# A change to a kernel

A Trainium2 kernel in raw Bass for eight cores. Each change is traced through the code before it is run; then its result is given, and at the end why.

## The inputs

From the reference program:

~~~python
D_MODEL = 2048
BATCH = 1
SEQ = 512
DEPTH = 1
N_MEM = 256
HEAD_DIM = 128
GDN_HEADS = 8
SB_HEADS = 4
MEM_HEADS = 4
GDN_WIDTH = GDN_HEADS * HEAD_DIM
SB_WIDTH = SB_HEADS * HEAD_DIM
MEM_WIDTH = MEM_HEADS * HEAD_DIM
MIX_WIDTH = GDN_WIDTH + SB_WIDTH + MEM_WIDTH
IN_COLS = 4 * GDN_WIDTH + 2 * GDN_HEADS + 3 * SB_WIDTH + MEM_WIDTH
CONV_WIDTH = 4
GDN_CHUNK = 64
SB_BLOCK = 128
PEER_HEADS = 8
PEER_N_KEYS = 128
PEER_N_EXPERTS = PEER_N_KEYS * PEER_N_KEYS
PEER_TOPK = 16
PEER_D_HALF = 128
PEER_D_QUERY = 2 * PEER_D_HALF
PEER_TOKEN_BLOCK = 128
DEEPNORM_ALPHA = (2 * DEPTH) ** 0.25
DEEPNORM_BETA = (8 * DEPTH) ** -0.25
LN_EPS = 1e-5
RMS_EPS = 1e-6
kernel_name = 'hybrid_gdn_stickbreak_mem_peer_deepnorm'
_drawn_inputs = setup_inputs
def setup_inputs(seed: int = 0) -> dict:
    key = jax.random.key(seed)
    ks = jax.random.split(key, 32)
    f32 = jnp.float32
    L = DEPTH
    def nrm(k, shape, scale):
        return jax.random.normal(k, shape, f32) * scale
    def gain(k, shape):
        return 1.0 + 0.02 * jax.random.normal(k, shape, f32)
    def bias(k, shape):
        return 0.02 * jax.random.normal(k, shape, f32)
    dt = jnp.exp(jax.random.uniform(ks[6], (L, GDN_HEADS), f32, math.log(1e-3), math.log(1e-1)))
    return {
        'x': nrm(ks[0], (BATCH, SEQ, D_MODEL), 1.0),
        'mem': nrm(ks[1], (BATCH, N_MEM, D_MODEL), 1.0),
        'ln_emb_w': gain(ks[2], (D_MODEL,)),
        'ln_emb_b': bias(ks[3], (D_MODEL,)),
        'w_in': nrm(ks[4], (L, D_MODEL, IN_COLS), D_MODEL ** -0.5),
        'conv_w': nrm(ks[5], (L, CONV_WIDTH, 3 * GDN_WIDTH), CONV_WIDTH ** -0.5),
        'a_log': jnp.log(jax.random.uniform(ks[7], (L, GDN_HEADS), f32, 1.0, 16.0)),
        'dt_bias': dt + jnp.log(-jnp.expm1(-dt)),
        'gdn_norm_w': gain(ks[8], (L, HEAD_DIM)),
        'sb_norm_w': gain(ks[9], (L, SB_WIDTH)),
        'mem_norm_w': gain(ks[10], (L, MEM_WIDTH)),
        'ln_mem_w': gain(ks[11], (L, D_MODEL)),
        'ln_mem_b': bias(ks[12], (L, D_MODEL)),
        'w_mem_kv': nrm(ks[13], (L, D_MODEL, 2 * MEM_WIDTH), D_MODEL ** -0.5),
        'w_out': nrm(ks[14], (L, MIX_WIDTH, D_MODEL), MIX_WIDTH ** -0.5 * DEEPNORM_BETA),
        'ln1_w': gain(ks[15], (L, D_MODEL)),
        'ln1_b': bias(ks[16], (L, D_MODEL)),
        'peer_wq': nrm(ks[17], (L, D_MODEL, PEER_HEADS * PEER_D_QUERY), D_MODEL ** -0.5),
        'peer_keys1': nrm(ks[18], (L, PEER_N_KEYS, PEER_D_HALF), PEER_D_HALF ** -0.5),
        'peer_keys2': nrm(ks[19], (L, PEER_N_KEYS, PEER_D_HALF), PEER_D_HALF ** -0.5),
        'peer_u': nrm(ks[20], (L, PEER_N_EXPERTS, D_MODEL), D_MODEL ** -0.5),
        'peer_v': nrm(ks[21], (L, PEER_N_EXPERTS, D_MODEL), DEEPNORM_BETA),
        'ln2_w': gain(ks[22], (L, D_MODEL)),
        'ln2_b': bias(ks[23], (L, D_MODEL)),
    }
def setup_inputs(seed=0):
    import zlib
    import numpy as np
    out = dict(_drawn_inputs(seed))
    spreads = {}
    factors = {'gdn_norm_w': 3.017,
     'sb_norm_w': 3.048,
     'mem_norm_w': 2.969,
     'ln2_w': 2.826,
     'ln2_b': 2.879}
    for name, (base, spread) in spreads.items():
        noise = np.random.default_rng([zlib.crc32(name.encode()), seed]).standard_normal(out[name].shape)
        drawn = base * np.exp(spread * noise) if base else spread * noise
        out[name] = __import__('jax').numpy.asarray(drawn.astype(out[name].dtype))
    for name, factor in factors.items():
        out[name] = (out[name] * factor).astype(out[name].dtype)
    return out
~~~

## The kernel

This version passes the check below. Parts that the changes do not touch are left out, as marked.

~~~python
from contextlib import ExitStack, contextmanager
import numpy as np
import concourse.bass as bass
from concourse import mybir
F32 = mybir.dt.float32
F32R = mybir.dt.float32r
U32 = mybir.dt.uint32
ALU = mybir.AluOpType
ACT = mybir.ActivationFunctionType
AX_X = mybir.AxisListType.X
CORES = 8
P = 128
T = 512
OWN = T // CORES
# ... lines 15 to 17 left out
D = 2048
KD = D // P
M = 256
MB = M // P
GH, SH, MH = 8, 4, 4
HEADS = GH + SH + MH
# ... lines 24 to 26 left out
PH, KEYS, TOPK = 8, 128, 16
EXPERTS = KEYS * KEYS
HALVES = P // OWN
PICKS = TOPK // HALVES
STEPS = PH * PICKS
UNIT = 2048
COLS = 512
DB = D // COLS
KQ = UNIT // COLS
LN_EPS, RMS_EPS = 1e-5, 1e-6
ALPHA = 2.0 ** 0.25
SCALE = float(P) ** -0.5
# ... lines 39 to 45 stand in the diff
U_SQ, U_MQ, U_SK, U_SV = range(4)
U_Q, U_K, U_V, U_Z = range(4)
UNITS_MEM, UNITS_ATT, UNITS_GDN, UNITS_OUT, UNITS_Q = 2 * MH, 4 * SH, 4 * GH, DB * HEADS // KQ, 2 * PH
EARLY_HEADS = [*range(GH, HEADS), *range(GH - 1)]
# ... lines 50 to 56 stand in the diff
Q0 = OUT0 + UNITS_OUT
IS_SPLIT = [True] * UNITS_MEM + [u in (U_SK, U_SV) for _ in range(SH) for u in range(4)]
IS_SPLIT += [u in (U_K, U_V) for _ in range(GH) for u in range(4)]
# ... lines 60 to 72 stand in the diff
AHEAD = 31
FILLS = [[6] + [5] * 16 + [5] * 2 + [4] + [3, 4, 3, 4, 3, 4, 3] + [2, 2]] * (GH - 2)
FILLS += [[6] + [5] * 16 + [5] * 2 + [2] + [1] * 7 + [1, 0], [3] + [2] * 2 + [4, 5] * 7 + [4] * 2 + [4] + [3] * 7 + [0]]
SHARED, SHARE = range(2, UNITS_MEM), 1408
PLAIN_START = 6
def over_blocks(tile):
    return tile.unsqueeze(1).to_broadcast([P, TB, tile.shape[-1]])
def over_columns(col):
    return col.unsqueeze(2).to_broadcast([P, TB, P])
def blocks(tile):
    return tile.rearrange("p (b n) -> p b n", b=TB)
def twice(tile):
    return tile.unsqueeze(1).to_broadcast([P, HALVES, OWN])
class Chain:
    def __init__(self, eng, sem):
        self.eng, self.sem, self.n = eng, sem, 0
    def mark(self, ins):
        self.n += 1
        ins.then_inc(self.sem, 1)
    def wait(self):
        self.eng.wait_ge(self.sem, self.n)
# ... lines 94 to 99 left out
        ctx.semaphores = []
# ... lines 101 to 103 left out
def phase_semaphore(nc, ctx, name):
    ctx.semaphores.append(nc.alloc_semaphore(name))
    return ctx.semaphores[-1]
class Core:
    def __init__(self, nc, ctx, dram):
        self.nc, self.dram = nc, dram
        def sb(name, shape, dt=F32):
# ... lines 111 to 116 stand in the diff
        self.tri_ge = sb("tri_ge", [P, P])
        self.half_neg = sb("half_neg", [P, TB + 1])
# ... lines 119 to 146 stand in the diff
        if c < GDN0:
            return self.dram["w_att"][c - ATT0]
        if c < OUT0:
            return self.dram["w_gdn"][c - GDN0]
# ... lines 151 to 162 stand in the diff
    def wait_loaded(self, eng, c):
# ... lines 164 to 178 stand in the diff
    def split_lo(self, eng, c):
        hi, lo = self.parts(c)
        eng.wait_ge(self.s_hi, ORDER[c] + 1)
        cols = slice(0, SHARE if c in SHARED else UNIT)
        eng.tensor_tensor(lo[:, cols], self.slot(c)[:, cols], hi[:, cols].bitcast(F32), ALU.subtract).then_inc(self.s_lo, PIECES)
    def split_piece(self, eng, c, i):
        hi, lo = self.parts(c)
        cols = slice(i * PIECE, (i + 1) * PIECE)
        if i == 0:
            eng.wait_ge(self.s_hi, ORDER[c] + 1)
        eng.tensor_tensor(lo[:, cols], self.slot(c)[:, cols], hi[:, cols].bitcast(F32), ALU.subtract).then_inc(self.s_lo, 1)
    def split_rest(self, eng, c):
        hi, lo = self.parts(c)
        eng.wait_ge(self.s_hi, ORDER[c] + 1)
        eng.tensor_tensor(lo[:, SHARE:], self.slot(c)[:, SHARE:], hi[:, SHARE:].bitcast(F32), ALU.subtract).then_inc(self.s_rest, 1)
    def wait_split(self, eng, c):
        eng.wait_ge(self.s_lo, PIECES * (ORDER[c] + 1))
        if c in SHARED:
            eng.wait_ge(self.s_rest, SHARED.index(c) + 1)
    def project_split(self, pe, out, c, hi, lo, part=(0, SPLIT_MM)):
        w_hi, w_lo = self.parts(c)
        for m in range(*part):
# ... lines 201 to 206 left out
            if m == SPLIT_MM - 1:
                mm.then_inc(self.s_split_used, 1)
    def project_plain(self, pe, out, c, x, part=(0, PLAIN_MM)):
        for k in range(*part):
# ... lines 211 to 213 left out
            if k == PLAIN_MM - 1:
                mm.then_inc(self.s_plain_used, 1)
def constants(core):
    nc = core.nc
    with phase(nc) as ctx:
# ... lines 219 to 221 left out
        def _(pool):
# ... lines 223 to 239 left out
class LayerNorm:
# ... lines 241 to 243 left out
        self.core, self.slots = core, slots
# ... lines 245 to 254 left out
    def variance(self, dve, chain, n, rows=P):
        m = n % self.slots
        chain.link(dve.bn_aggr(self.mean_var[0:rows, m, :], self.stats[0:rows, m, :, :]))
        dve.tensor_scalar(self.var[0:rows, m, :], self.mean_var[0:rows, m, 1:2], LN_EPS, None, ALU.add).then_inc(self.s_var, 1)
    def power(self, pool, n, rows=P):
        m = n % self.slots
        pool.wait_ge(self.s_var, n + 1)
        pool.tensor_tensor(self.rstd[0:rows, m, :], self.var[0:rows, m, :], self.core.half_neg[0:rows, 0:1], ALU.pow).then_inc(self.s_rstd, 1)
    def shift_of(self, dve, n, rows=P):
        m = n % self.slots
        dve.wait_ge(self.s_rstd, n + 1)
        dve.scalar_tensor_tensor(out=self.shift[0:rows, m, :], in0=self.mean_var[0:rows, m, 0:1], scalar=-1.0,
                                 in1=self.rstd[0:rows, m, :], op0=ALU.mult, op1=ALU.mult).then_inc(self.s_shift, 1)
    def scale(self, act, n, out, x, rows=P):
        m = n % self.slots
        act.wait_ge(self.s_shift, n + 1)
        act.activation(out, x, ACT.Identity, scale=self.rstd[0:rows, m, :], bias=self.shift[0:rows, m, :]).then_inc(self.s_scaled, 1)
    def center(self, dve, out, x, weight, rows=P):
        dve.scalar_tensor_tensor(out=out, in0=x, scalar=self.mean_var[0:rows, 0, 0:1], in1=weight,
                                 op0=ALU.subtract, op1=ALU.mult).then_inc(self.s_scaled, 1)
    def finish(self, dve, n, x, bias, signal, rows=P):
# ... lines 276 to 278 left out
    def weigh(self, eng, n, x, weight):
        eng.wait_ge(self.s_scaled, n + 1)
        eng.tensor_tensor(x, x, weight, ALU.mult).then_inc(self.s_weighed, 1)
    def add_bias(self, eng, n, x, bias, signal):
        eng.wait_ge(self.s_weighed, n + 1)
        eng.tensor_tensor(x, x, bias, ALU.add).then_inc(signal, 1)
def embed(core):
    nc, dram = core.nc, core.dram
    tiles = [("mem", b) for b in range(MB)] + [("x", b) for b in range(TB)]
    OWN_TILE = len(tiles) - 1
    SLOTS, BANKS = 3, 4
    with phase(nc) as ctx:
        def sb(name, shape, dt=F32):
            return ctx.enter_context(nc.sbuf_tensor(name, shape, dt))
        def sem(name):
            return phase_semaphore(nc, ctx, "embed_" + name)
        mem_hi, mem_lo = sb("mem_hi", [P, KD, M], F32R), sb("mem_lo", [P, KD, M], F32R)
        rows = [core.raw[:, EARLY, :], core.raw[:, EARLY + 3, :], core.h1[:, :]]
# ... lines 297 to 303 left out
        s_row, s_kept = [sem(f"rows_loaded{r}") for r in range(SLOTS)], sem("own_rows_kept")
        s_normed, s_turned, s_t_hi, s_t_lo = sem("rows_normed"), sem("rows_turned"), sem("turned_hi"), sem("turned_lo")
# ... lines 306 to 314 left out
        def _(sp):
            def load_rows(n):
                kind, b = tiles[n]
                sp.dma_start(row(n), dram[kind][b * P:(b + 1) * P, :]).then_inc(s_row[n % SLOTS], 16)
            def load_params(tile, name, signal):
                sp.dma_start(tile, dram[name].partition_broadcast(P)).then_inc(signal, 16)
            sp.dma_start(mem_weight_row, dram["ln_mem_w"].unsqueeze(0)).then_inc(s_mem_weight, 16)
# ... lines 322 to 324 left out
            sp.dma_start(real[:, :], dram["real_rows"]).then_inc(s_real, 16)
# ... lines 326 to 330 left out
            sp.wait_ge(s_normed, MB)
            load_params(bias, "ln_emb_b", s_bias)
            for n in range(SLOTS, len(tiles)):
                sp.wait_ge(s_turned, 4 * (n - SLOTS + 1))
# ... lines 335 to 346 left out
        def _(pool):
# ... lines 348 to 361 left out
        def _(pe):
# ... lines 363 to 391 left out
        def slots(n, q):
            kind, b = tiles[n]
            hi, lo = (core.act_hi, core.act_lo) if kind == "x" else (mem_hi, mem_lo)
            return [a[:, 4 * q:4 * q + 4, b * P:(b + 1) * P] for a in (hi, lo)]
        @block.scalar
        def _(act):
# ... lines 398 to 425 left out
        def _(dve):
# ... lines 427 to 433 left out
            def low_parts(n):
                for q in range(4):
                    u = 4 * n + q
                    dve.wait_ge(s_t_hi, u + 1)
                    hi, lo = slots(n, q)
# ... lines 439 to 477 left out
def attention(core):
    nc, dram = core.nc, core.dram
    bank = core.bank
    with phase(nc) as ctx:
        def sb(name, shape, dt=F32):
            return ctx.enter_context(nc.sbuf_tensor(name, shape, dt))
        def sem(name):
            return phase_semaphore(nc, ctx, "attention_" + name)
# ... lines 486 to 493 left out
        before, not_before = sb("before", [P, OWN]), sb("not_before", [P, OWN])
# ... lines 495 to 524 left out
        def _(sp):
# ... lines 526 to 531 left out
        def _(pe):
# ... lines 533 to 617 left out
        def _(act):
            act.preload_act_table_set("natural_log_exp_and_others")
            def copied(c, dst, src, signal, scale=1.0):
                act.wait_ge(core.s_split_used if IS_SPLIT[c] else core.s_plain_used, ORDER[c] + 1)
                act.activation(dst, src, ACT.Copy, scale=scale).then_inc(signal, 1)
            def take_turned(s):
                act.wait_ge(s_svt, s + 1)
                act.activation(svt[:, :, :], blocks(SVT_PS), ACT.Copy).then_inc(s_svt_sb, 1)
                act.wait_ge(s_probt, s + 1)
                act.activation(prob_t[:, :, :], PROBT_PS, ACT.Copy).then_inc(s_probt_sb, 1)
# ... lines 628 to 630 left out
            act.activation(wg_parts[:, :, 0, :], wg[:, :, :], ACT.Copy).then_inc(s_g_split, 1)
            for s in range(SH):
# ... lines 633 to 638 left out
                act.activation(z[:, :, :], Z_PS, ACT.Copy).then_inc(s_z_sb, 1)
# ... lines 640 to 644 left out
                act.activation(mvt[:, :, :], MVT_PS.rearrange("p (b n) -> p b n", b=MB), ACT.Copy).then_inc(s_mvt_sb, 1)
# ... lines 646 to 654 left out
        def _(dve):
            def norm(s):
# ... lines 657 to 667 left out
                dve.tensor_tensor(o[:, :, :], o[:, :, :], rstd[:, :].unsqueeze(2).to_broadcast([OWN, 2, P]), ALU.mult).then_inc(s_on, 1)
            def weigh(s):
                dve.wait_ge(s_turned, s + 1)
                for kind, head in ((MEM, GH + SH + s), (STICK, GH + s)):
                    hi, lo = core.o_parts[:, head, 0, :], core.o_parts[:, head, 1, :]
                    w = norm_w[:, 2 * s + kind:2 * s + kind + 1]
                    dve.tensor_scalar(hi, OT_PS[:, kind, :], w, None, ALU.mult).then_inc(s_ot, 1)
# ... lines 675 to 702 left out
        def _(pool):
# ... lines 704 to 707 left out
            pool.tensor_tensor(before[:, :], core.tri_le[:, P - OWN:P], core.ident[:, P - OWN:P], ALU.subtract).then_inc(s_const, 1)
            pool.wait_ge(s_const, 1)
            pool.tensor_scalar(not_before[:, :], before[:, :], 1e30, -1e30, ALU.mult, ALU.add).then_inc(s_const, 1)
            pool.wait_ge(s_const, 2)
            core.split_lo(pool, unit(0, U_SV))
            for s in range(SH):
# ... lines 714 to 716 left out
                pool.tensor_tensor(soft[:, LAST, :], soft[:, LAST, :], before[:, :], ALU.mult).then_inc(s_masked, 1)
# ... lines 718 to 722 left out
def delta_net(core):
    nc, dram = core.nc, core.dram
    bank = core.bank
    Q, K, V, Z = U_Q, U_K, U_V, U_Z
    with phase(nc) as ctx:
        def sb(name, shape, dt=F32):
            return ctx.enter_context(nc.sbuf_tensor(name, shape, dt))
        def sem(name):
            return phase_semaphore(nc, ctx, "delta_" + name)
# ... lines 732 to 762 left out
        s_conv, s_tanh, s_y = ([sem(f"{n}_{x}") for x in "qkvz"] for n in ("conv", "tanh", "silu"))
# ... lines 764 to 771 left out
        s_v_mm, s_v, s_s_mm, s_s = sem("v_new_mm"), sem("v_new_ready"), sem("state_mm"), sem("state_ready")
        s_o_mm, s_o, s_o_sq, s_ms, s_rstd, s_on, s_o_turned, s_ot = (
            sem("o_" + n) for n in ("mm", "scaled", "square_sums", "mean_squares", "rstd", "normed", "turned", "gated"))
        s_rows, s_mixed, s_partial = sem("own_rows_loaded"), sem("columns_mixed"), sem("partial_added")
        block = ctx.enter_context(nc.Block())
        def unit(h, u):
# ... lines 778 to 784 stand in the diff
        def kind(k):
            return gate_cols[:, :, k, :].rearrange("p h b -> p b h")
        def per_head(row):
            return row.unsqueeze(1).to_broadcast([P, TB, GH])
        def quarter(tile, n, half):
            return tile[0:P // 2, n * P + half * (P // 2):n * P + (half + 1) * (P // 2)]
        def quarters(tile, half):
            return tile[0:P // 2, :].rearrange("p (b a n) -> p b a n", b=TB, a=2)[:, :, half, :]
        y_k, y_v = y_kv[:, 0, :], y_kv[:, 1, :]
        in_own = slice(FIRST_OWN, T)
        PRE = {Q: pre_q[:, :], K: pre_kv[:, 0, :], V: pre_kv[:, 1, :], Z: pre_z[:, :]}
        Y = {Q: y_q[:, :], K: y_k, V: y_v, Z: y_z[:, :]}
# ... lines 797 to 800 left out
        def load_runs(eng, h):
            rows = dram["run_rows"].rearrange("(b h) p -> h b p", h=GH)[h]
            eng.dma_start(log_run[:, :].rearrange("p (b n) -> p b n", b=TB), rows.partition_broadcast(P)).then_inc(s_log_run, 16)
        @block.sync
        def _(sp):
            sp.dma_start(dt_bias[:, :], dram["dt_bias"].partition_broadcast(P)).then_inc(s_g_in, 16)
            sp.dma_start(a_log[:, :], dram["a_log"].partition_broadcast(P)).then_inc(s_g_in, 16)
            sp.dma_start(conv_w[:, :, :, :].rearrange("p h c k -> p (h c k)"), dram["conv_w"]).then_inc(s_params, 16)
            sp.dma_start(norm_w[:, :], dram["gdn_norm_w"]).then_inc(s_params, 16)
            sp.dma_start(core.h1[0:OWN, :], dram["h_kept"]).then_inc(s_rows, 16)
            sp.wait_ge(s_run_rows, 1)
# ... lines 812 to 823 stand in the diff
            def broadcast_betas(h):
                pe.wait_ge(s_beta_row, h + 1)
                pe.matmul(bank[:, 3, :], core.ones[:, :], beta_row[:, :, :], start=True, stop=True).then_inc(s_beta_b, 1)
            def turn_keys(h):
# ... lines 828 to 830 left out
                for n in range(TB):
                    mm = pe.transpose(chunk(bank[:, 6, :], n), chunk(y_k, n), core.ident[:, :])
# ... lines 833 to 836 left out
            def project(h, u, part=None):
                if part is None or part[0] == 0:
                    before = {Q: (V, h), K: (Z, h), V: (Q, h + 1), Z: (K, h + 1)}[u]
                    if before[1]:
                        pe.wait_ge(s_copied[before[0]], before[1])
# ... lines 842 to 854 left out
            def mix(n):
                b, term = MIX[n]
                d, i = divmod(b, len(EARLY_HEADS))
                c, place = OUT0 + b // KQ, b % KQ
# ... lines 859 to 873 left out
                if place == KQ - 1 and term != 0:
                    mm.then_inc(core.s_plain_used if term is None else core.s_split_used, 1)
# ... lines 876 to 890 left out
            def turn_outputs(h):
                pe.wait_ge(s_on, h + 1)
                pe.transpose(OT_PS, o[:, :], core.ident[0:OWN, 0:OWN]).then_inc(s_o_turned, 1)
            def turn(h):
                more = h + 1 < GH
                places = iter(FILLS[h])
# ... lines 897 to 943 left out
                for n in range(TB):
# ... lines 945 to 956 left out
                    pe.wait_ge(s_v, TB * h + n + 1)
# ... lines 958 to 979 left out
            flat = glog[:, :, :].rearrange("p b h -> p (b h)")
            pe.matmul(bank[0:TB * GH, 2, 0:P], flat, core.tri_le[:, :], start=True, stop=True).then_inc(s_g_sums, 1)
# ... lines 982 to 997 left out
        def _(act):
# ... lines 999 to 1085 left out
        def _(dve):
            chain = Chain(dve, s_chain)
            def conv(h, x, some):
                if some[0] == 0:
                    dve.wait_ge(s_copied[x], h + 1)
                for tap in some:
                    src, w = PRE[x][:, tap:tap + WIDE[x]], conv_w[:, h, x, tap:tap + 1]
                    if tap == 0:
                        ins = dve.tensor_scalar(Y[x], src, w, None, ALU.mult)
                    else:
                        ins = dve.scalar_tensor_tensor(out=Y[x], in0=src, scalar=w, in1=Y[x], op0=ALU.mult, op1=ALU.add)
# ... lines 1097 to 1137 left out
            def apply_gate(h):
# ... lines 1139 to 1142 left out
                else:
                    hi, lo = core.o_parts[:, h, 0, :], core.o_parts[:, h, 1, :]
# ... lines 1145 to 1154 left out
            def turn(h):
# ... lines 1156 to 1231 left out
                for n in range(TB):
                    dve.wait_ge(s_v_mm, TB * h + n + 1)
                    dve.tensor_copy(chunk(v_new, n), chunk(bank[:, 7, :], n)).then_inc(s_v, 1)
# ... lines 1235 to 1257 left out
            def add_partial(d):
# ... lines 1259 to 1262 left out
                else:
                    dve.wait_ge(core.s_split_used, ORDER[OUT0 + EARLY_BLOCKS // KQ - 1] + 1)
# ... lines 1265 to 1267 left out
            def link(ins):
                g_links[0] += 1
                ins.then_inc(s_g_dve, 1)
# ... lines 1271 to 1321 left out
        def _(pool):
# ... lines 1323 to 1362 left out
            power(GH - 1)
def project_queries(core, pe, h1_t, h, some):
    for k in some:
        i, j = divmod(k, KD // 2)
# ... lines 1367 to 1374 stand in the diff
    nc, dram, h1 = core.nc, core.dram, core.h1
    bank = core.bank
    with phase(nc) as ctx:
        def sb(name, shape, dt=F32):
            return ctx.enter_context(nc.sbuf_tensor(name, shape, dt))
        def sem(name):
            return phase_semaphore(nc, ctx, "mix_out_" + name)
        ln_w, ln_b = core.ln1_params()
        ln = LayerNorm(core, ctx, "ln1", 1)
        s_chain, s_mixed, s_normed = (sem(n) for n in ("dve_chain", "columns_mixed", "h1_normed"))
        s_turned, s_kept = sem("h1_turned"), sem("h1_t_copied")
        block = ctx.enter_context(nc.Block())
        QUARTER_KD = KD // DB
        last_unit = Q0 - 1
        def cols(tile, d):
            return tile[:, d * COLS:(d + 1) * COLS]
# ... lines 1391 to 1402 stand in the diff
            for d in range(DB):
                mm = pe.matmul(bank[:, OUT_BANK[d], :], core.o_last[:, :, :].rearrange("p a n -> p (a n)"),
                               cols(core.slot(last_unit), d), start=False, stop=True)
                mm.then_inc(s_mixed if d < DB - 1 else core.s_plain_used, 1)
            for d in range(DB):
                pe.wait_ge(s_normed, d + 1)
                for j in range(QUARTER_KD):
                    k = QUARTER_KD * d + j
                    mm = pe.transpose(bank[:, 4 + d, j * P:(j + 1) * P], h1[:, k * P:(k + 1) * P], core.ident[:, :])
# ... lines 1412 to 1415 left out
            pe.wait_ge(s_kept, DB)
            project_queries(core, pe, h1_t, 0, range(KD - QUARTER_KD, KD))
        @block.scalar
        def _(act):
            for d in range(DB):
                act.wait_ge(s_turned, d + 1)
                act.activation(h1_t[:, QUARTER_KD * d:QUARTER_KD * (d + 1), :],
                               bank[:, 4 + d, :].rearrange("p (k n) -> p k n", k=QUARTER_KD), ACT.Copy).then_inc(s_kept, 1)
        @block.vector
        def _(dve):
            chain = Chain(dve, s_chain)
            for d in range(DB):
                if d < DB - 1:
                    dve.wait_ge(s_mixed, d + 1)
                else:
                    dve.wait_ge(core.s_plain_used, ORDER[last_unit] + 1)
# ... lines 1432 to 1435 left out
            for some in (range(DB // 2), range(DB // 2, DB)):
                for d in some:
                    ln.center(dve, cols(h1, d), bank[:, OUT_BANK[d], :], cols(ln_w, d))
                dve.wait_ge(ln.s_rstd, 1)
                for d in some:
                    ln.finish(dve, d, cols(h1, d), cols(ln_b, d), s_normed)
        @block.gpsimd
        def _(pool):
            ln.power(pool, 0)
# ... lines 1445 to 1459 stand in the diff
        rank_i, rank = sb("rank_i", [P, 2, TOPK], U32), sb("rank", [P, 2, TOPK])
        hit, chosen = sb("hit", [P, 2, C]), sb("chosen", [P, 2, TOPK])
# ... lines 1462 to 1473 stand in the diff
        s_folded, s_normed, s_iota = sem("halves_folded"), sem("out_normed"), sem("iota_made")
# ... lines 1475 to 1486 stand in the diff
                sp.wait_ge(s_normed, d + 1)
                sp.dma_start(dram["out"][:, d * COLS:(d + 1) * COLS], cols(out_rows, d)).then_inc(core.s_out, 16)
            sp.wait_ge(core.s_out, 16 * DB)
# ... lines 1490 to 1547 stand in the diff
            def top16(x, spare, val, idx, n):
                for b in range(n):
                    chain.mark(dve.max(val[:, b, 0:8], x[:, b, :]))
                chain.wait()
                for b in range(n):
                    chain.mark(dve.max_index(idx[:, b, 0:8], val[:, b, 0:8], x[:, b, :]))
                    chain.mark(dve.match_replace(spare[:, b, :], val[:, b, 0:8], x[:, b, :], NEG))
                chain.wait()
                for b in range(n):
                    chain.mark(dve.max(val[:, b, 8:16], spare[:, b, :]))
                chain.wait()
                for b in range(n):
                    chain.mark(dve.max_index(idx[:, b, 8:16], val[:, b, 8:16], spare[:, b, :]))
                chain.wait()
# ... lines 1562 to 1569 stand in the diff
                dve.wait_ge(s_read, h + 1)
                top16(cand, cand_left, top, pos, 1)
                chain.mark(dve.tensor_scalar(rank_i[:, 0, :], pos[:, 0, :], 4, None, ALU.logical_shift_right))
                chain.mark(dve.tensor_scalar(rank_i[:, 1, :], pos[:, 0, :], TOPK - 1, None, ALU.bitwise_and))
                dve.tensor_tensor(gate[:, :], top[:, 0, :], top[:, 0, 0:1].to_broadcast([P, TOPK]), ALU.subtract).then_inc(s_shifted, 1)
                chain.wait()
                chain.link(dve.tensor_copy(rank[:, :, :], rank_i[:, :, :]))
                chain.link(dve.tensor_tensor(hits, rank[:, :, :].unsqueeze(3).to_broadcast(pair),
                                             iota[:, :].unsqueeze(1).unsqueeze(1).to_broadcast(pair), ALU.is_equal))
                chain.link(dve.tensor_tensor(hits, hits, best_f[:, :, :].unsqueeze(2).to_broadcast(pair), ALU.mult))
                chain.link(dve.tensor_reduce(chosen[:, :, :], hits, AX_X, ALU.add))
                here = slice(PICKS * h, PICKS * (h + 1))
                for half in range(HALVES):
                    rows, mine = slice(half * OWN, (half + 1) * OWN), slice(half * PICKS, (half + 1) * PICKS)
                    dve.scalar_tensor_tensor(out=expert[rows, here], in0=chosen[rows, 0, mine], scalar=float(KEYS), in1=chosen[rows, 1, mine],
                                             op0=ALU.mult, op1=ALU.add).then_inc(s_expert, 1)
                dve.wait_ge(s_exp, h + 1)
                chain.link(dve.reciprocal(inv[:, :], total[:, :]))
                for half in range(HALVES):
                    rows, mine = slice(half * OWN, (half + 1) * OWN), slice(half * PICKS, (half + 1) * PICKS)
# ... lines 1590 to 1596 stand in the diff
                here = slice(GROUP * g, GROUP * (g + 1))
                dve.wait_ge(s_gelu, g + 1)
                dve.wait_ge(s_gates, HALVES * (GROUP * g // PICKS + 1))
                dve.tensor_tensor(weights[:, here], dots[:, here], gates[:, here], ALU.mult).then_inc(s_weights, 1)
            def accumulate(e):
                dve.wait_ge(s_v[e % V_SLOTS], 16 * (e // V_SLOTS + 1))
# ... lines 1603 to 1609 stand in the diff
                    dot(i)
                if i >= LAG:
                    if (i - LAG) % GROUP == 0:
                        weigh((i - LAG) // GROUP)
                    accumulate(i - LAG)
# ... lines 1615 to 1619 left out
            dve.tensor_scalar(acc[:, :], h1[:, :], first_half[:, :], None, ALU.mult).then_inc(s_acc, 1)
            for h in range(PH):
# ... lines 1622 to 1625 left out
            for i in range(STEPS, STEPS + LAG):
                step(i)
            for d in range(DB):
# ... lines 1629 to 1633 left out
            for d in range(DB):
                ln.center(dve, cols(out_rows, d), bank[0:OWN, 4 + d, :], cols(ln_w, d), OWN)
            dve.wait_ge(ln.s_rstd, 1)
            for d in range(DB):
# ... lines 1638 to 1646 stand in the diff
                if i < STEPS:
                    if i % PICKS == 0:
# ... lines 1649 to 1660 stand in the diff
        core = Core(nc, ctx, dram)
        constants(core)
        with ExitStack() as act_ctx:
            core.open_activations(act_ctx)
            with ExitStack() as mem_ctx:
                core.open_memory(mem_ctx)
                embed(core)
# ... lines 1668 to 1674 stand in the diff
def kernel(**inputs):
    import concourse.bacc as bacc
    from concourse.bass_utils import run_bass_kernel_spmd
    a = {k: np.asarray(v) for k, v in inputs.items()}
    def by_column_block(w):
        n = w.shape[1] // P
        return w.reshape(KD, P, n, P).transpose(2, 1, 0, 3).reshape(n, P, UNIT)
    def by_head_block(w):
        w = w.reshape(HEADS, P, DB, COLS)
        early = w[EARLY_HEADS].transpose(2, 0, 1, 3).reshape(EARLY_BLOCKS // KQ, KQ, P, COLS)
        return np.concatenate([early.transpose(0, 2, 1, 3).reshape(-1, P, UNIT), w[GH - 1].reshape(1, P, UNIT)])
# ... lines 1686 to 1692 left out
    shared = {
# ... lines 1694 to 1701 left out
        "att_norm_w": np.stack([a["mem_norm_w"][0].reshape(MH, P), a["sb_norm_w"][0].reshape(SH, P)],
                               axis=1).reshape(MH + SH, P).T,
# ... lines 1704 to 1713 left out
    for core in range(CORES):
# ... lines 1715 to 1721 left out
    dram = {name[3:]: nc.dram_tensor(name, v.shape, F32, kind="ExternalInput").ap() for name, v in maps[0].items()}
    dram["h_kept"] = nc.dram_tensor("h_kept", (OWN, D), F32).ap()
    dram["run_rows"] = nc.dram_tensor("run_rows", (TB * GH, P), F32).ap()
    dram["out"] = nc.dram_tensor("out", (OWN, D), F32, kind="ExternalOutput").ap()
# ... lines 1726 to 1728 left out
~~~

## The check

Each version is built for the chip and then run in the instruction-level simulator with its race detector on. The run must end, and the outputs must be finite and agree with the reference within bounds. A version can fail by a data race, a semaphore race, a deadlock, NaN or inf, wrong values, a read of memory that it has not written, or a refusal by the build. The simulator fills memory that was never written with NaN and refuses most reads of bytes that still belong to an earlier tile.

## Change 1, to the kernel above

~~~diff
--- before.py
+++ after.py
@@ -39,7 +39,8 @@
 NEG = -3.0e38
 RAW = 6
 EARLY = RAW - 4
-LATE_RAW = 5
+HI_SLOT, LO_SLOT, PART_SLOT = RAW, RAW + 4, RAW + 8
+SLOTS = RAW + 12
 G_RUN, G_BETA_HALF, G_NEG_BETA, G_BETA_EXP, G_TO_END, G_TOTAL = range(6)
 G_KINDS = 6
 U_MK, U_MV = range(2)
@@ -50,7 +51,7 @@
 EARLY_BLOCKS = DB * len(EARLY_HEADS)
 GATES_BANK = 6
 OUT_BANK = (2, 3, 0, 1)
-QUERY_BANK, SCORE_BANK = OUT_BANK[0], (0, 3)
+QUERY_BANK, SCORE_BANK = ((2, 3), (0, 1)), 4
 ATT0 = UNITS_MEM
 GDN0 = ATT0 + UNITS_ATT
 OUT0 = GDN0 + UNITS_GDN
@@ -60,13 +61,19 @@
 PLAIN_MIX = (1, 2)
 IS_SPLIT += [i not in PLAIN_MIX for i in range(UNITS_OUT - 1)] + [False] * (1 + UNITS_Q)
 UNITS = len(IS_SPLIT)
+MIX_SPLIT = [c for c in range(OUT0, Q0 - 1) if IS_SPLIT[c]]
 ORDER = [sum(x == IS_SPLIT[c] for x in IS_SPLIT[:c]) for c in range(UNITS)]
-SLOT = [c % (EARLY if c < UNITS_MEM else RAW) for c in range(Q0 + RAW)]
-SLOT += [RAW + n for n in range(LATE_RAW)]
-SLOT += [SLOT[c - RAW - LATE_RAW] for c in range(len(SLOT), UNITS)]
+SLOT = [c % (EARLY if c < UNITS_MEM else RAW) for c in range(OUT0 + RAW)]
+SLOT += [LO_SLOT + i for i in range(4)]
+SLOT += [SLOT[OUT0 + i] for i in range(UNITS_OUT - RAW - 4)]
+LATER = [SLOT[OUT0 + i] for i in range(RAW + 4, UNITS_OUT)]
+SLOT += [PART_SLOT + 2, PART_SLOT + 3] + [LO_SLOT + i for i in range(4)]
+SLOT += [LATER[0], LATER[1], HI_SLOT, LATER[2], HI_SLOT + 1, LATER[3], HI_SLOT + 2, LATER[4], HI_SLOT + 3, LATER[5]]
+LN1_SLOT = PART_SLOT
+assert len(SLOT) == UNITS
 EARLIER = [[b for b in range(c) if SLOT[b] == SLOT[c]] for c in range(UNITS)]
 SPLIT_MM, PLAIN_MM = 3 * KD, KD
-MIX_SLOTS = KD * T // UNIT
+HI_RING = 4
 MIX = [(b, term) for b in range(EARLY_BLOCKS) for term in (range(2) if IS_SPLIT[OUT0 + b // KQ] else (None,))]
 PIECES = 4
 PIECE = UNIT // PIECES
@@ -111,6 +118,9 @@
             return ctx.enter_context(nc.sbuf_tensor(name, shape, dt))
         def sem(name):
             return ctx.enter_context(nc.semaphore(name))
+        def over(name, other, shape, dt=F32, other_shape=None, other_dt=F32R):
+            place = -(-nc.sbuf_base // 32) * 32
+            return sb(name, shape, dt), nc.alloc_sbuf_tensor_at(other, other_shape or shape, other_dt, offset=place)
         self.ident = sb("ident", [P, P])
         self.ones = sb("ones", [P, P])
         self.tri_le = sb("tri_le", [P, P])
@@ -119,28 +129,29 @@
         self.both = sb("both", [P, P])
         self.o_last = sb("o_last", [P, HALVES, OWN])
         self.h1 = sb("h1", [P, D])
-        self.raw = sb("w_raw", [P, RAW, UNIT])
+        self.raw, self.mix_lo = over("w_raw", "w_lo_in_place", [P, RAW, UNIT])
         self.bank = ctx.enter_context(nc.psum_tensor("bank", [P, 8, 512], F32))
-        self.s_loaded = [sem(f"w_loaded{r}") for r in range(RAW + LATE_RAW)]
+        self.act_hi, self.act_hi_raw = over("act_hi", "act_hi_raw", [P, KD, T], F32R, [P, 4, UNIT], F32)
+        self.act_lo, self.act_lo_raw = over("act_lo", "act_lo_raw", [P, KD, T], F32R, [P, 4, UNIT], F32)
+        self.w_hi, self.w_hi_raw = over("w_hi", "w_hi_raw", [P, 2, UNIT], F32R, [P, 2, UNIT], F32)
+        self.w_lo, self.w_lo_raw = over("w_lo", "w_lo_raw", [P, 2, UNIT], F32R, [P, 2, UNIT], F32)
+        self.slots = [a[:, j, :] for a, n in ((self.raw, RAW), (self.act_hi_raw, 4), (self.act_lo_raw, 4), (self.w_hi_raw, 2), (self.w_lo_raw, 2))
+                      for j in range(n)]
+        self.s_loaded = [sem(f"w_loaded{r}") for r in range(SLOTS)]
         self.s_hi, self.s_lo, self.s_rest = sem("w_hi_done"), sem("w_lo_done"), sem("w_lo_rest_done")
         self.s_split_used, self.s_plain_used = sem("w_split_used"), sem("w_plain_used")
         self.s_ln1, self.s_out = sem("ln1_params_loaded"), sem("out_written")
     def open_activations(self, ctx):
         def sb(name, shape, dt=F32):
             return ctx.enter_context(self.nc.sbuf_tensor(name, shape, dt))
-        self.act_hi, self.act_lo = sb("act_hi", [P, KD, T], F32R), sb("act_lo", [P, KD, T], F32R)
         self.act_own = sb("act_own", [P, KD, PAD + OWN])
         self.o_parts = sb("o_parts", [P, HEADS, 2, OWN], F32R)
-        self.w_hi, self.w_lo = (sb(n, [P, 2, UNIT], F32R) for n in ("w_hi", "w_lo"))
     def open_memory(self, ctx):
         self.mk, self.mv = (ctx.enter_context(self.nc.sbuf_tensor(n, [P, MH, M], F32)) for n in ("mk", "mv"))
-    def open_late_slots(self, ctx):
-        self.late_raw = ctx.enter_context(self.nc.sbuf_tensor("late_raw", [P, LATE_RAW, UNIT], F32))
     def slot(self, c):
-        n = SLOT[c]
-        return self.raw[:, n, :] if n < RAW else self.late_raw[:, n - RAW, :]
+        return self.slots[SLOT[c]]
     def ln1_params(self):
-        return [self.slot(Q0 + 2 + i) for i in range(2)]
+        return [self.slots[LN1_SLOT + i] for i in range(2)]
     def source(self, c):
         if c < ATT0:
             return self.dram["w_mem_kv"][c]
@@ -151,12 +162,20 @@
         if c < Q0:
             return self.dram["w_out"][c - OUT0]
         return self.dram["peer_wq"][c - Q0]
+    def wait_used(self, eng, c):
+        eng.wait_ge(self.s_split_used if IS_SPLIT[c] else self.s_plain_used, ORDER[c] + 1)
     def wait_slot(self, sp, c):
-        before = EARLIER[c][-1:]
-        if before and IS_SPLIT[before[0]]:
+        before, n = EARLIER[c][-1:], SLOT[c]
+        if before and IS_SPLIT[before[0]] and before[0] <= OUT0:
             self.wait_split(sp, before[0])
         elif before:
-            sp.wait_ge(self.s_plain_used, ORDER[before[0]] + 1)
+            self.wait_used(sp, before[0])
+        elif n >= PART_SLOT:
+            self.wait_used(sp, OUT0)
+        elif n >= LO_SLOT:
+            sp.wait_ge(self.s_split_used, ORDER[OUT0])
+        elif n >= HI_SLOT:
+            self.wait_used(sp, MIX_SPLIT[len(MIX_SPLIT) - HI_RING + n - HI_SLOT])
     def load_unit(self, sp, c):
         self.wait_slot(sp, c)
         sp.dma_start(self.slot(c), self.source(c)).then_inc(self.s_loaded[SLOT[c]], 16)
@@ -164,15 +183,16 @@
         eng.wait_ge(self.s_loaded[SLOT[c]], 16 * (len(EARLIER[c]) + 1))
     def parts(self, c):
         if OUT0 < c < Q0:
-            j = (ORDER[c] - ORDER[OUT0] - 1) % MIX_SLOTS
-            flat = (a[:, :, :].rearrange("p k t -> p (k t)") for a in (self.act_hi, self.act_lo))
-            return [a[:, j * UNIT:(j + 1) * UNIT] for a in flat]
+            j, n = (ORDER[c] - ORDER[OUT0] - 1) % HI_RING, SLOT[c]
+            hi, lo = (a[:, :, :].rearrange("p k t -> p (k t)") for a in (self.act_hi, self.act_lo))
+            lo = self.mix_lo[:, n, :] if n < RAW else lo[:, (n - LO_SLOT) * UNIT:(n - LO_SLOT + 1) * UNIT]
+            return hi[:, j * UNIT:(j + 1) * UNIT], lo
         return self.w_hi[:, ORDER[c] % 2, :], self.w_lo[:, ORDER[c] % 2, :]
     def split_hi(self, act, c):
         n = ORDER[c]
         self.wait_loaded(act, c)
         if OUT0 < c < Q0:
-            act.wait_ge(self.s_split_used, max(ORDER[OUT0], n + 1 - MIX_SLOTS))
+            act.wait_ge(self.s_split_used, max(ORDER[OUT0], n - HI_RING))
         elif n >= 2:
             act.wait_ge(self.s_split_used, n - 1)
         act.activation(self.parts(c)[0], self.slot(c), ACT.Copy).then_inc(self.s_hi, 1)
@@ -778,7 +798,6 @@
             return GDN0 + 4 * h + u
         def later(h, u):
             return unit(h + 2, u) if h + 2 < GH else MIX_SPLIT[(K, V).index(u)]
-        MIX_SPLIT = [c for c in range(OUT0, Q0 - 1) if IS_SPLIT[c]]
         EARLY_HI = 4
         def chunk(tile, n):
             return tile[:, n * P:(n + 1) * P]
@@ -812,12 +831,12 @@
             sp.dma_start(dram["run_rows"], run_rows).then_inc(s_run_kept, 16)
             sp.wait_ge(s_run_kept, 16)
             load_runs(sp, 0)
-            for c in range(GDN0 + RAW, Q0 + 2):
+            for c in range(GDN0 + RAW, OUT0 + RAW + 7):
                 core.load_unit(sp, c)
-            for i, (tile, name) in enumerate(zip(core.ln1_params(), ("ln1_w", "ln1_b"))):
-                core.wait_slot(sp, Q0 + 2 + i)
+            core.wait_used(sp, OUT0)
+            for tile, name in zip(core.ln1_params(), ("ln1_w", "ln1_b")):
                 sp.dma_start(tile, dram[name].partition_broadcast(P)).then_inc(core.s_ln1, 16)
-            for c in range(Q0 + 4, Q0 + RAW - 1):
+            for c in [Q0, Q0 + 1, *range(OUT0 + RAW + 7, Q0), *range(Q0 + 2, UNITS - 1)]:
                 core.load_unit(sp, c)
         @block.tensor
         def _(pe):
@@ -1367,8 +1386,9 @@
         c = Q0 + 2 * h + i
         if j == 0:
             core.wait_loaded(pe, c)
-        mm = pe.matmul(core.bank[:, QUERY_BANK, 0:2 * P], h1_t[:, k, :], core.slot(c)[:, j * 2 * P:(j + 1) * 2 * P],
-                       start=(k == 0), stop=(k == KD - 1))
+        for u in range(2):
+            mm = pe.matmul(core.bank[:, QUERY_BANK[h % 2][u], 0:OWN], core.slot(c)[:, (2 * j + u) * P:(2 * j + u + 1) * P], h1_t[:, k, 0:OWN],
+                           start=(k == 0), stop=(k == KD - 1))
         if j == KD // 2 - 1:
             mm.then_inc(core.s_plain_used, 1)
 def mix_out(core, h1_t, keys, s_keys):
@@ -1391,12 +1411,7 @@
         @block.sync
         def _(sp):
             sp.dma_start(keys[:, :, :], dram["peer_keys"].rearrange("p (s k) -> p s k", s=2)).then_inc(s_keys, 16)
-            for c in range(Q0 + RAW, Q0 + RAW + LATE_RAW):
-                core.load_unit(sp, c)
-            core.load_unit(sp, Q0 + RAW - 1)
-            sp.wait_ge(s_normed, DB)
-            for c in range(Q0 + 2, Q0 + 4):
-                core.load_unit(sp, c)
+            core.load_unit(sp, UNITS - 1)
         @block.tensor
         def _(pe):
             core.wait_loaded(pe, last_unit)
@@ -1445,15 +1460,15 @@
 def experts(core, h1_t, keys, s_keys):
     nc, dram, h1 = core.nc, core.dram, core.h1
     bank = core.bank
-    U_SLOTS, V_SLOTS, V_LATE, LAG, GROUP = 5, 5, 4, 5, 4
+    U_SLOTS, V_SLOTS, V_LATE, LAG, GROUP = 9, 9, 4, 5, 4
     C = TOPK * TOPK
     with phase(nc) as ctx:
         def sb(name, shape, dt=F32):
             return ctx.enter_context(nc.sbuf_tensor(name, shape, dt))
         def sem(name):
             return phase_semaphore(nc, ctx, "experts_" + name)
-        q, q_t = sb("q", [P, 2, P]), sb("q_t", [P, 2, P])
-        score, left = sb("score", [P, 2, KEYS]), sb("left", [P, 2, KEYS])
+        q_t = sb("q_t", [P, 2, HALVES, OWN])
+        left = sb("left", [P, 2, KEYS])
         best, best_i, best_f = sb("best", [P, 2, TOPK]), sb("best_i", [P, 2, TOPK], U32), sb("best_f", [P, 2, TOPK])
         cand, cand_left = sb("cand", [P, 1, C]), sb("cand_left", [P, 1, C])
         top, pos = sb("top", [P, 1, TOPK]), sb("pos", [P, 1, TOPK], U32)
@@ -1462,12 +1477,15 @@
         gate, total, inv = sb("gate", [P, TOPK]), sb("gate_total", [P, 1]), sb("gate_inv", [P, 1])
         expert, gates = sb("expert", [P, STEPS], U32), sb("gates", [P, STEPS])
         dots, weights = sb("dots", [P, STEPS]), sb("weights", [P, STEPS])
-        u_rows, v_rows, acc = sb("u_rows", [P, U_SLOTS, D]), sb("v_rows", [P, V_SLOTS, D]), sb("acc", [P, D])
+        rows, acc = sb("rows", [P, 2, D]), sb("acc", [P, D])
         first_half, iota = sb("first_half", [P, 1]), sb("iota", [P, TOPK])
-        ln_w, ln_b = core.raw[0:OWN, 0, :], core.raw[0:OWN, 1, :]
+        U_PLACES = [(core.slots[LN1_SLOT + i], Q0) for i in range(2)] + [(core.slot(Q0 + i), Q0 + i) for i in range(2)]
+        U_PLACES += [(rows[:, i, :], None) for i in range(2)] + [(core.slot(Q0 + i), Q0 + i) for i in range(2, 5)]
+        V_PLACES = [(core.slot(Q0 + i), Q0 + i) for i in range(5, 14)]
+        ln_w, ln_b = (core.slot(Q0 + i)[0:OWN, :] for i in (14, 15))
         ln = LayerNorm(core, ctx, "ln2", 1)
         s_params, s_chain, s_const = sem("ln2_params_loaded"), sem("dve_chain"), sem("constants")
-        s_q, s_q_turned, s_q_t, s_score_mm, s_score, s_read = sem("q_copied"), sem("q_turned"), sem("q_t_copied"), sem("score_mm"), sem("score_copied"), sem("score_read")
+        s_q_t, s_score_mm, s_read = sem("q_t_copied"), sem("score_mm"), sem("score_read")
         s_shifted, s_exp, s_expert, s_gates = sem("top_shifted"), sem("top_exp"), sem("experts_chosen"), sem("gates_ready")
         s_u, s_v = [sem(f"u_rows{r}") for r in range(U_SLOTS)], [sem(f"v_rows{r}") for r in range(V_SLOTS)]
         s_dot, s_gelu, s_weights, s_acc = sem("dots"), sem("gelu"), sem("weights"), sem("accumulated")
@@ -1475,12 +1493,13 @@
         block = ctx.enter_context(nc.Block())
         def cols(tile, d):
             return tile[:, d * COLS:(d + 1) * COLS]
-        out_rows = v_rows[0:OWN, 0, :]
+        def scores(h):
+            here = slice(h % 2 * 2 * KEYS, (h % 2 + 1) * 2 * KEYS)
+            return bank[:, SCORE_BANK + h // 2, here].rearrange("p (u k) -> p u k", u=2)
+        out_rows = V_PLACES[0][0][0:OWN, :]
         @block.sync
         def _(sp):
-            for c in range(Q0 + RAW + LATE_RAW, UNITS):
-                core.load_unit(sp, c)
-            sp.wait_ge(core.s_plain_used, ORDER[UNITS - 1] + 1)
+            core.wait_used(sp, UNITS - 1)
             for tile, name in ((ln_w, "ln2_w"), (ln_b, "ln2_b")):
                 sp.dma_start(tile, dram[name].partition_broadcast(OWN)).then_inc(s_params, 16)
             for d in range(DB):
@@ -1490,58 +1509,58 @@
         @block.tensor
         def _(pe):
             for h in range(PH):
+                if h >= 2:
+                    pe.wait_ge(s_q_t, h - 1)
                 if h:
-                    pe.wait_ge(s_q, h)
                     project_queries(core, pe, h1_t, h, range(KD))
-                pe.wait_ge(s_q, h + 1)
-                for u in range(2):
-                    mm = pe.transpose(bank[:, 1, u * P:(u + 1) * P], q[:, u, :], core.ident[:, :])
-                mm.then_inc(s_q_turned, 1)
-                if h >= 2:
-                    pe.wait_ge(s_score, h - 1)
                 pe.wait_ge(s_q_t, h + 1)
                 if h == 0:
                     pe.wait_ge(s_keys, 16)
                 for u in range(2):
-                    mm = pe.matmul(bank[:, SCORE_BANK[h % 2], u * KEYS:(u + 1) * KEYS], q_t[:, u, :], keys[:, u, :], start=True, stop=True)
+                    mm = pe.matmul(scores(h)[:, u, :], q_t[:, u, :, :].rearrange("p a n -> p (a n)"), keys[:, u, :], start=True, stop=True)
                 mm.then_inc(s_score_mm, 1)
+            pe.wait_ge(s_read, PH)
             for d in range(DB):
                 pe.wait_ge(s_acc, STEPS + 1 + d)
                 pe.matmul(bank[0:OWN, 4 + d, :], core.both[:, 0:OWN], cols(acc, d), start=True, stop=True).then_inc(s_folded, 1)
         @block.scalar
         def _(act):
             def queries(h):
-                act.wait_ge(core.s_plain_used, ORDER[Q0 + 2 * h + 1] + 1)
-                act.activation(q[:, :, :].rearrange("p s n -> p (s n)"), bank[:, QUERY_BANK, 0:2 * P], ACT.Copy).then_inc(s_q, 1)
-                act.wait_ge(s_q_turned, h + 1)
-                act.activation(q_t[:, :, :].rearrange("p s n -> p (s n)"), bank[:, 1, 0:2 * P], ACT.Copy).then_inc(s_q_t, 1)
-            def scores(h):
-                act.wait_ge(s_score_mm, h + 1)
-                if h:
-                    act.wait_ge(s_read, h)
-                act.activation(score[:, :, :].rearrange("p s k -> p (s k)"), bank[:, SCORE_BANK[h % 2], 0:2 * KEYS], ACT.Copy).then_inc(s_score, 1)
+                core.wait_used(act, Q0 + 2 * h + 1)
+                for u in range(2):
+                    q = bank[:, QUERY_BANK[h % 2][u], 0:OWN].unsqueeze(1).to_broadcast([P, HALVES, OWN])
+                    ins = act.activation(q_t[:, u, :, :], q, ACT.Copy)
+                ins.then_inc(s_q_t, 1)
             def exps(h):
                 act.wait_ge(s_shifted, h + 1)
                 act.activation(gate[:, :], gate[:, :], ACT.Exp, accum_out=total[:, :]).then_inc(s_exp, 1)
-            def gelus(h):
-                for g in range(PICKS // GROUP * h, PICKS // GROUP * (h + 1)):
-                    act.wait_ge(s_dot, GROUP * (g + 1))
-                    here = slice(GROUP * g, GROUP * (g + 1))
-                    act.activation(dots[:, here], dots[:, here], ACT.Gelu).then_inc(s_gelu, 1)
+            def gelu(g):
+                act.wait_ge(s_dot, GROUP * (g + 1))
+                here = slice(GROUP * g, GROUP * (g + 1))
+                act.activation(dots[:, here], dots[:, here], ACT.Gelu).then_inc(s_gelu, 1)
+            GROUPS = PICKS // GROUP
             queries(0)
-            scores(0)
             act.preload_act_table_set("exp_and_others")
-            for h in range(PH):
-                if h + 1 < PH:
-                    queries(h + 1)
-                    scores(h + 1)
+            queries(1)
+            exps(0)
+            queries(2)
+            exps(1)
+            act.preload_act_table_set("gelu_and_others")
+            queries(3)
+            gelu(0)
+            queries(4)
+            queries(5)
+            gelu(1)
+            queries(6)
+            queries(7)
+            for h in range(2, PH):
+                act.preload_act_table_set("exp_and_others")
                 exps(h)
-                if h:
-                    act.preload_act_table_set("gelu_and_others")
-                    gelus(h - 1)
-                    if h + 1 < PH:
-                        act.preload_act_table_set("exp_and_others")
-            gelus(PH - 1)
+                act.preload_act_table_set("gelu_and_others")
+                for g in range(GROUPS * (h - 1), GROUPS * h):
+                    gelu(g)
+            for g in range(GROUPS * (PH - 1), GROUPS * PH):
+                gelu(g)
         @block.vector
         def _(dve):
             chain = Chain(dve, s_chain)
@@ -1562,8 +1581,8 @@
             pair = [P, 2, TOPK, TOPK]
             hits = hit[:, :, :].rearrange("p s (k a) -> p s k a", a=TOPK)
             def route(h):
-                dve.wait_ge(s_score, h + 1)
-                top16(score, left, best, best_i, 2)
+                dve.wait_ge(s_score_mm, h + 1)
+                top16(scores(h), left, best, best_i, 2)
                 chain.mark(dve.tensor_copy(best_f[:, :, :], best_i[:, :, :]))
                 dve.tensor_tensor(cand[:, 0, :].rearrange("p (k a) -> p k a", a=TOPK), best[:, 0, :].unsqueeze(2).to_broadcast([P, TOPK, TOPK]),
                                   best[:, 1, :].unsqueeze(1).to_broadcast([P, TOPK, TOPK]), ALU.add).then_inc(s_read, 1)
@@ -1590,7 +1609,7 @@
                     dve.tensor_scalar(gates[rows, here], gate[rows, mine], inv[rows, :], None, ALU.mult).then_inc(s_gates, 1)
             def dot(e):
                 dve.wait_ge(s_u[e % U_SLOTS], 16 * (e // U_SLOTS + 1))
-                x = u_rows[:, e % U_SLOTS, :]
+                x = U_PLACES[e % U_SLOTS][0]
                 dve.scalar_tensor_tensor(out=x, in0=x, scalar=1.0, in1=h1[:, :], op0=ALU.mult, op1=ALU.mult,
                                          accum_out=dots[:, e:e + 1]).then_inc(s_dot, 1)
             def weigh(g):
@@ -1603,7 +1622,7 @@
                 dve.wait_ge(s_weights, e // GROUP + 1)
                 dve.wait_ge(s_acc, e + 1)
                 for some in [slice(0, D)] if e < STEPS - 1 else [slice(d * COLS, (d + 1) * COLS) for d in range(DB)]:
-                    dve.scalar_tensor_tensor(out=acc[:, some], in0=v_rows[:, e % V_SLOTS, some], scalar=weights[:, e:e + 1], in1=acc[:, some],
+                    dve.scalar_tensor_tensor(out=acc[:, some], in0=V_PLACES[e % V_SLOTS][0][:, some], scalar=weights[:, e:e + 1], in1=acc[:, some],
                                              op0=ALU.mult, op1=ALU.add).then_inc(s_acc, 1)
             def step(i):
                 if i < STEPS:
@@ -1638,9 +1657,12 @@
                 ln.finish(dve, d, cols(out_rows, d), cols(ln_b, d), s_normed, OWN)
         @block.gpsimd
         def _(pool):
-            def gather(table, e, rows, slots, landed):
-                pool.indirect_dma_start(rows[:, e % slots, :], None, dram[table],
-                                        bass.IndirectOffsetOnAxis(ap=expert[:, e:e + 1], axis=0)).then_inc(landed[e % slots], 16)
+            def gather(table, e, places, landed):
+                tile, c = places[e % len(places)]
+                if e < len(places) and c is not None:
+                    core.wait_used(pool, c)
+                pool.indirect_dma_start(tile, None, dram[table],
+                                        bass.IndirectOffsetOnAxis(ap=expert[:, e:e + 1], axis=0)).then_inc(landed[e % len(places)], 16)
             pool.iota(iota[:, :], pattern=[[1, TOPK]], base=0, channel_multiplier=0,
                       allow_small_or_imprecise_dtypes=True).then_inc(s_iota, 1)
             for i in range(STEPS + V_LATE):
@@ -1649,12 +1671,12 @@
                         pool.wait_ge(s_expert, HALVES * (i // PICKS + 1))
                     if i >= U_SLOTS:
                         pool.wait_ge(s_dot, i - U_SLOTS + 1)
-                    gather("peer_u", i, u_rows, U_SLOTS, s_u)
+                    gather("peer_u", i, U_PLACES, s_u)
                 if i >= V_LATE:
                     e = i - V_LATE
                     if e >= V_SLOTS:
                         pool.wait_ge(s_acc, e - V_SLOTS + 2)
-                    gather("peer_v", e, v_rows, V_SLOTS, s_v)
+                    gather("peer_v", e, V_PLACES, s_v)
             ln.power(pool, 0, OWN)
 def build(nc, dram, stop=99):
     with ExitStack() as ctx:
@@ -1668,7 +1690,6 @@
                 attention(core)
             delta_net(core)
         h1_t = ctx.enter_context(nc.sbuf_tensor("h1_t", [P, KD, P], F32))
-        core.open_late_slots(ctx)
         keys, s_keys = ctx.enter_context(nc.sbuf_tensor("keys", [P, 2, KEYS], F32)), ctx.enter_context(nc.semaphore("keys_loaded"))
         mix_out(core, h1_t, keys, s_keys)
         experts(core, h1_t, keys, s_keys)
~~~

### Trace

1. Hunks in order.
 - Constants: `HI_SLOT, LO_SLOT, PART_SLOT` = 6, 10, 14; `SLOTS` = 18; query banks ((2,3),(0,1)); `SCORE_BANK` 4.
 - `SLOT`, `LATER`, `MIX_SPLIT` and `HI_RING = 4` replace the late slots and `MIX_SLOTS`.
 - `Core`: `act_hi`, `act_lo`, `w_hi`, `w_lo` become persistent, with F32 aliases; `w_raw` gets the F32R alias `mix_lo`.
 - `wait_used` is new; `wait_slot`, `parts` and `split_hi` are rewritten.
 - delta_net load order; `project_queries` now writes q transposed into two banks.
 - mix_out loads only unit 87.
 - experts: the q transpose and the score copy go away, DVE reads scores from PSUM, and the gather places are old slots, but for two in `rows`.
 - build: the late slots are dropped.

2. Numbers. OWN = 64, HALVES = 2, PICKS = 8, STEPS = 64. ATT0 = 8, GDN0 = 24, OUT0 = 56, Q0 = 72, UNITS = 88. Split mix units are 56 and 59..70; plain ones are 57, 58, 71. Split orders: 8 + 8 + 16 = 32 before OUT0, so ORDER[56] = 32, ORDER[59] = 33, ORDER[70] = 44. Plain orders: 57 is 24, 58 is 25, 71 is 26, 72 is 27, 87 is 42.

3. Slot list. Units 56..61 take 2,3,4,5,0,1; 62..65 take 10..13; 66..71 take 2,3,4,5,0,1 (`LATER` likewise); 72, 73 take 16, 17; 74..77 take 10..13; 78..87 take 2,3,6,4,7,5,8,0,9,1. The total is 88, so the assert holds.

4. Does each load wait for the slot's last reader?
 - Unit 62 waits `s_split_used` >= 32, the end of GDN split projections; its bytes are `act_lo`. The old split waited for the same count before overwriting that memory.
 - Unit 66 (slot 2, after 56) uses `wait_split`, correct because 56 puts its parts in `w_hi`/`w_lo`.
 - Unit 69 (slot 5, after 59) waits `s_split_used` >= 34, needed because lo is now in place.
 - Unit 74 waits for 62 used. Unit 80 (slot 6) waits for `MIX_SPLIT[9]` = 67, whose ring place is (41 - 33) % 4 = 0, and slot 6 is that place. Units 82, 84, 86 pair with 68, 69, 70.
 - Unit 87 (slot 1) waits for 71 used. LN1 and units 72, 73 wait for OUT0 used, 33.
 These close.

5. In-place lo: `split_piece` waits `s_hi`, so ACT has read the raw slot, then the subtract writes the same element it reads, through an F32R alias. The next load into that slot is held by `wait_used`. Closed.

6. Hi ring. Place is `(ORDER[c] - ORDER[OUT0] - 1) % HI_RING`, so order n reuses the place of order n-4. `s_split_used` reaches k+1 when order k is used. The overwrite therefore needs `s_split_used` >= n-3. Before: `n + 1 - MIX_SLOTS`, with MIX_SLOTS = 16*512/2048 = 4, that is n-3. Now: `act.wait_ge(self.s_split_used, max(ORDER[OUT0], n - HI_RING))`, that is n-4.
 - First trips: unit 59, n = 33, max(32, 29) = 32, place 0 fresh. Unit 62, n = 36, max(32, 32) = 32, place 3 fresh.
 - First reuse: unit 63, n = 37, place 0, previously unit 59 (order 33). Needed 34, waited 33. The value 33 only says OUT0 is finished.
 - Middle: unit 66, n = 40, place 3, previously 62 (order 36). Needed 37, waited 36.
 - Last: unit 70, n = 44, place 3, previously 66 (order 40). Needed 41, waited 40.

7. Is the missing count supplied by another wait? `wait_loaded` on unit 63 leads to its load, which waits only `s_split_used` >= 32. Unit 66's load waits for 56 split; unit 69's reaches 34 and 70's reaches 35, against needs of 40 and 41. The lo split follows `s_hi`, so it cannot precede the hi write. PE's `mix` increments `s_split_used` only at `place == KQ - 1 and term != 0`, after all eight matmuls of a unit. ACT may thus write `act_hi` place 0 for 63 while PE still reads it for 59. The ACT call sites in delta_net are left out; an unrelated wait there could order some of the eight reuses. The printed protocol does not, and the old bound was exactly tight. This is a write after read between ACT and PE.

8. Query banks. Head 0 writes banks 2 and 3 in mix_out. These are `OUT_BANK[0]` and `OUT_BANK[1]`, and DVE centers both before it finishes either. The early projection lines are left out; the final one waits `s_kept` >= DB. Head h >= 2 waits `s_q_t` >= h-1, which is head h-2 copied from the same pair. Each u has its own bank, so the start flags do not clear each other's accumulation. `q_t` is rewritten only after the projection of h+1, which PE completes after the scores of h, because the Trainium skill (TensorE page) has matmuls complete in program order. Closed.

9. Score banks. `scores(h)` uses bank `4 + h // 2`, columns 0:256 for even h and 256:512 for odd h. PE's head 1 waits only `s_q_t` >= 2 and then writes bank 4. DVE's `route(0)`, released by `s_score_mm` >= 1, reads bank 4 through `top16` over many instructions. `s_read` is waited by PE only after the loop, so nothing holds head 1's matmul away from these reads. The columns differ but the bank and quadrants are equal. The PSUM page of the Trainium skill says two engines on one bank and quadrant collide even at disjoint columns. Pairs (2,3), (4,5) and (6,7) repeat it. A second fault of the same class.

10. ACT order in experts: exps(0), exps(1), gelu(0), gelu(1), exps(2), gelu(2), gelu(3), and so on, the old sequence with queries moved earlier. PE does not wait on `s_read` inside the head loop, so queries(2) to (7) need only `q_t` copies and loaded units. No cycle shows.

11. Gather places. The first use of each place waits `wait_used` on its Q unit; `rows` is fresh. Places 0 and 1 were LN1, read in the earlier phase. `out_rows` is V place 0, whose last gather is e = 63 (63 % 9 = 0). The fold for d waits `s_acc` >= STEPS+1+d, and `s_folded` precedes the centers, so accumulate(63) is over. Units 86 and 87 hold ln2 after `wait_used(UNITS - 1)`. Closed.

12. Space at the end: 48 + 64 + 32 KiB of slots, h1 8, h1_t 8, keys 1, `rows` 16, acc 8 is 185 KiB. Small tiles add roughly 13, under 208.

13. Ranking: the hi ring is met first, in delta_net, where the wait is one unit short and ACT can overwrite weights PE still reads. The shared score bank in experts follows. Both are unordered accesses, so the forecast is a data race, most likely reported on `act_hi` between `split_hi` and the mix matmuls.

Verdict before the run: it fails with a data race (chance of passing: 4 in 100).

### Result

The version failed with a data race.

~~~text
RaceCondition: Single-core race (core 0)
READ(act_hi) without proper synchronization with prior op WRITE(act_hi) which is Activation instruction #270, but this READ is only synchronized with Activation instructions through #265.
Prior Instruction I-4974 : ACT Activation wait:S[w_split_used]>=33 out=[dt.float32r@act_hi_set:[[8192, 128], [1, 2048]]] in=[dt.float32@act_lo_raw_51_set+2048:[[8192, 128], [1, 2048]], 0, 1, 0] func=ActivationFunctionType.Copy  update:S[w_hi_done]++1
Current Instruction I-6161 : DVE TensorTensor wait:S[w_hi_done]>=34 out=[dt.float32r@w_lo_in_place_49_set+10240:[[12288, 128], [1, 512]]] in=[dt.float32@w_raw_set+10240:[[12288, 128], [1, 512]], dt.float32@act_hi_set:[[8192, 128], [1, 512]]] op=AluOpType.subtract  update:S[w_lo_done]++1
~~~

## Trying a fix

Step 6: instruction #270 splits unit 63 at `w_split_used` >= 33 instead of 34, while DVE still reads unit 59's `act_hi` place; restore n + 1 - HI_RING. Step 9's shared score bank gets paired score matmuls: waiting for `s_read` at every head would deadlock against queries(7) before exps(2).

~~~diff
--- before.py
+++ after.py
@@ -193,5 +193,5 @@
         self.wait_loaded(act, c)
         if OUT0 < c < Q0:
-            act.wait_ge(self.s_split_used, max(ORDER[OUT0], n - HI_RING))
+            act.wait_ge(self.s_split_used, max(ORDER[OUT0], n + 1 - HI_RING))
         elif n >= 2:
             act.wait_ge(self.s_split_used, n - 1)
@@ -1468,5 +1468,5 @@
         def sem(name):
             return phase_semaphore(nc, ctx, "experts_" + name)
-        q_t = sb("q_t", [P, 2, HALVES, OWN])
+        q_t = sb("q_t", [P, 2, 2, HALVES, OWN])
         left = sb("left", [P, 2, KEYS])
         best, best_i, best_f = sb("best", [P, 2, TOPK]), sb("best_i", [P, 2, TOPK], U32), sb("best_f", [P, 2, TOPK])
@@ -1514,10 +1514,13 @@
                 if h:
                     project_queries(core, pe, h1_t, h, range(KD))
+                if h % 2 == 0:
+                    continue
                 pe.wait_ge(s_q_t, h + 1)
-                if h == 0:
+                if h == 1:
                     pe.wait_ge(s_keys, 16)
-                for u in range(2):
-                    mm = pe.matmul(scores(h)[:, u, :], q_t[:, u, :, :].rearrange("p a n -> p (a n)"), keys[:, u, :], start=True, stop=True)
-                mm.then_inc(s_score_mm, 1)
+                for g in (h - 1, h):
+                    for u in range(2):
+                        mm = pe.matmul(scores(g)[:, u, :], q_t[:, g % 2, u, :, :].rearrange("p a n -> p (a n)"), keys[:, u, :], start=True, stop=True)
+                    mm.then_inc(s_score_mm, 1)
             pe.wait_ge(s_read, PH)
             for d in range(DB):
@@ -1530,5 +1533,5 @@
                 for u in range(2):
                     q = bank[:, QUERY_BANK[h % 2][u], 0:OWN].unsqueeze(1).to_broadcast([P, HALVES, OWN])
-                    ins = act.activation(q_t[:, u, :, :], q, ACT.Copy)
+                    ins = act.activation(q_t[:, h % 2, u, :, :], q, ACT.Copy)
                 ins.then_inc(s_q_t, 1)
             def exps(h):
@@ -1582,5 +1585,5 @@
             hits = hit[:, :, :].rearrange("p s (k a) -> p s k a", a=TOPK)
             def route(h):
-                dve.wait_ge(s_score_mm, h + 1)
+                dve.wait_ge(s_score_mm, 2 * (h // 2 + 1))
                 top16(scores(h), left, best, best_i, 2)
                 chain.mark(dve.tensor_copy(best_f[:, :, :], best_i[:, :, :]))
~~~

Unit 63 now waits for 34 and unit 70 for 41, so every place is released by its last PE use, which follows the DVE split. Both heads of a score bank are written before DVE reads it, and two `q_t` buffers hold the pair. ACT reaches queries(1) before exps(0), so no cycle shows. The second buffer adds 1 KiB, near 199 KiB in all. The main risk is another hidden race in the reused slots. Chance of passing: 71 in 100.

The patched version passed the check.

The run confirms that the patched version is clean in the simulator; it was not run on a chip. It cures the reported fault. The paired scores close step 9's bank sharing too, but no run reported that fault or tested the hunk alone. They give up starting route(0) before head 1's projection. That `s_read` waits would deadlock rests partly on left-out DVE lines; "follows the DVE split" rests on left-out PE lines of `mix`, and "near 199 KiB" on tiles that are not all printed.

## Why change 1 failed

A ring place may be rewritten only after its last reader. By `parts`, order n reuses the place of order n-4, which is finished when `s_split_used` reaches n-3. The kernel before the change waited for exactly that count through `n + 1 - MIX_SLOTS`, and PE's use of a unit likely follows its low-part subtract, so one wait covered both readers.

A chip could be harmed too: the Trainium skill (Trainium Architecture — The Big Picture) calls unsynchronised concurrent access to the same memory by independent engines a real hazard.

The trace in hindsight. The forecast was right, and step 6 decided it.

Step 7 is too narrow in "This is a write after read between ACT and PE": the reported pair is ACT with DVE. PE's reads lacked the same guard, but no run shows that pair. Step 5 closes the low-part subtract for its raw slot only and does not ask what holds its hi operand in the ring. Step 13 misplaces the report in "between `split_hi` and the mix matmuls": the reader is the TensorTensor.

The message settles step 7's doubt for this pair: no left-out ACT wait orders it.

Step 9's shared score bank was never reported. The patched version removes the overlap together with the ring fault, so its pass neither confirms nor refutes that step.

Step 7's "all eight matmuls" and step 8's early projections rest on left-out lines; step 12's "roughly 13" KiB is a guess.

To carry over. When a ring's reuse wait is rewritten, recompute the exact count at which the previous occupant is finished for the first reuse, and list every reader of the place, including the DVE low-part subtract as well as the matmuls.
